# A change to a kernel

A Trainium2 kernel in Tile for eight cores. Each change is traced through the code before it is run; then its result is given, and at the end why.

## The inputs

From the reference program:

~~~python
D_MODEL = 1024
BATCH = 1
SEQ = 512
DEPTH = 2
CHUNK = 64
Q_BLOCK = 128
N_MIXERS = 2
N_CONV_LAYERS = (DEPTH + 1) // 2
N_ATTN_LAYERS = DEPTH // 2
CONV_WIDTH = 31
N_HEADS = 8
HEAD_DIM = D_MODEL // N_HEADS // 2
V_DIM = 2 * HEAD_DIM
N_GROUPS = 4
EXPERTS_PER_GROUP = 8
N_EXPERTS = N_GROUPS * EXPERTS_PER_GROUP
TOP_K = 2
D_EXPERT = D_MODEL // 2
ROW_BLOCK = 256
EPS = 1e-6
kernel_name = "hybrid_conv_diffattn_hmoe"
_drawn_inputs = setup_float32
def setup_float32(seed: int = 0) -> dict:
    key = jax.random.key(0)
    ks = iter(jax.random.split(key, 32))
    f32 = jnp.float32
    def nrm(shape, scale):
        return jax.random.normal(next(ks), shape, f32) * scale
    def gain(shape):
        return 1.0 + nrm(shape, 0.02)
    D, NC, NA = D_MODEL, N_CONV_LAYERS, N_ATTN_LAYERS
    return {
        "x": nrm((BATCH, SEQ, D), 1.0),
        "norm1_g": gain((DEPTH, D)),
        "norm2_g": gain((DEPTH, D)),
        "conv_w_in": nrm((NC, D, 2 * D), D ** -0.5),
        "conv_b_in": nrm((NC, 2 * D), 0.02),
        "conv_dw": nrm((NC, CONV_WIDTH, D), CONV_WIDTH ** -0.5),
        "conv_dw_b": nrm((NC, D), 0.02),
        "conv_ln_g": gain((NC, D)),
        "conv_ln_b": nrm((NC, D), 0.02),
        "conv_w_out": nrm((NC, D, D), D ** -0.5),
        "conv_b_out": nrm((NC, D), 0.02),
        "attn_w_qkv": nrm((NA, D, 3 * D), D ** -0.5),
        "attn_q_g": gain((NA, HEAD_DIM)),
        "attn_k_g": gain((NA, HEAD_DIM)),
        "attn_lq1": nrm((NA, HEAD_DIM), 0.1),
        "attn_lk1": nrm((NA, HEAD_DIM), 0.1),
        "attn_lq2": nrm((NA, HEAD_DIM), 0.1),
        "attn_lk2": nrm((NA, HEAD_DIM), 0.1),
        "attn_subln_g": gain((NA, V_DIM)),
        "attn_w_o": nrm((NA, D, D), D ** -0.5),
        "moe_w_grp": nrm((DEPTH, D, N_GROUPS), D ** -0.5),
        "moe_b_grp": nrm((DEPTH, N_GROUPS), 0.01),
        "moe_w_exp": nrm((DEPTH, D, N_EXPERTS), D ** -0.5),
        "moe_b_exp": nrm((DEPTH, N_EXPERTS), 0.01),
        "moe_w1": nrm((DEPTH, N_EXPERTS, D, D_EXPERT), D ** -0.5),
        "moe_w3": nrm((DEPTH, N_EXPERTS, D, D_EXPERT), D ** -0.5),
        "moe_w2": nrm((DEPTH, N_EXPERTS, D_EXPERT, D), D_EXPERT ** -0.5),
    }
def setup_float32(seed=0):
    import zlib
    import numpy as np
    out = dict(_drawn_inputs(seed))
    spreads = {}
    factors = {'attn_q_g': 4.045,
     'attn_k_g': 3.078,
     'attn_lq1': 5.234,
     'attn_subln_g': 2.832,
     'moe_b_grp': 8.0,
     'moe_b_exp': 3.95}
    for name, (base, spread) in spreads.items():
        noise = np.random.default_rng([zlib.crc32(name.encode()), seed]).standard_normal(out[name].shape)
        drawn = base * np.exp(spread * noise) if base else spread * noise
        out[name] = __import__('jax').numpy.asarray(drawn.astype(out[name].dtype))
    for name, factor in factors.items():
        out[name] = (out[name] * factor).astype(out[name].dtype)
    return out
def setup_inputs():
    return {k: jnp.asarray(v).astype(jnp.bfloat16) for k, v in setup_float32(0).items()}
~~~

## The kernel

This version passes the check below. Parts that the changes do not touch are left out, as marked.

~~~python
import math
import concourse.bass as bass
import concourse.tile as tile
from concourse import mybir
from concourse.kernels.custom_comms.mesh import (
    tile_mesh_allgather_device,
    tile_mesh_alltoall_device,
)
F32 = mybir.dt.float32
BF = mybir.dt.bfloat16
FH = mybir.dt.float16
I32 = mybir.dt.int32
AF = mybir.ActivationFunctionType
OP = mybir.AluOpType
AX = mybir.AxisListType
E8 = ("core_a", "core_b", "hbm")
GROUPS = [list(range(8))]
EPS = 1e-6
LAM_INIT = 0.8 - 0.6 * math.exp(-0.3)
ENGINES = [getattr(mybir.EngineType, n) for n in ("Pool", "Activation", "PE", "DVE", "SP")]
CW = 31
NDVE = 8
CAP = 64
D = 1024
K8 = 8
def input_shard_spec():
    return {
        "moe_w1": (None, E8, None, None),
        "moe_w3": (None, E8, None, None),
        "moe_w2": (None, E8, None, None),
        "conv_dw": (None, None, E8),
        "conv_dw_b": (None, E8),
    }
SET_EXP = "natural_log_exp_and_others"
SET_SILU = "silu_and_others"
SET_SIG = "sigmoid_and_others"
class Act:
    def __init__(self, tc):
        self.tc, self.nc = tc, tc.nc
        self.since, self.pre = [], None
    def _order(self, a, b):
        self.tc.add_manual_dep(
            a.ins,
            b.ins.name,
            mybir.DependencyInfo(mybir.DependencyClass.NoSync, mybir.DependencyReason.DATA),
            reason="activation table",
        )
    def table(self, name):
        i = self.nc.scalar.preload_act_table_set(name)
        for p in self.since + ([self.pre] if self.pre is not None else []):
            self._order(i, p)
        self.since, self.pre = [], i
    def fence(self):
        self.since, self.pre = [], None
    def _add(self, i):
        if self.pre is not None:
            self._order(i, self.pre)
        self.since.append(i)
        return i
    def activation(self, *a, **k):
        return self._add(self.nc.scalar.activation(*a, **k))
    def copy(self, *a, **k):
        return self._add(self.nc.scalar.copy(*a, **k))
class Kern:
    def __init__(self, tc, ins, outs):
        self.tc, self.nc, self.ins, self.out = tc, tc.nc, ins, outs[0]
        self.act = Act(tc)
        self.wq = []
    def ps(self, shape, dt=F32, name="p"):
        return self.psA.tile(shape, dt, tag="p", name=name)
    def pss(self, shape, dt=F32, name="s"):
        return self.psB.tile(shape, dt, tag="s", bufs=1, name=name)
    def rstd(self, out, ss, n):
        nc = self.nc
        lt = self.tmp.tile(list(out.shape), F32, tag="lnt%d" % out.free_size(), name="lnt")
        self.act.activation(lt[:], ss, AF.Ln, bias=self.eps[: out.shape[0], :], scale=1.0 / n)
        self.act.activation(out, lt[:], AF.Exp, scale=-0.5)
    def warm(self, src, n, after=None):
        for i in range(n):
            m = self.nc.tensor.matmul(self.wps[:, 0 : src.free_size()], self.ones128[:], src, start=True, stop=True)
            if after is not None:
                self.order(m, after)
    def order(self, a, b):
        self.tc.add_manual_dep(
            a.ins,
            b.ins.name,
            mybir.DependencyInfo(mybir.DependencyClass.NoSync, mybir.DependencyReason.DATA),
            reason="order",
        )
    def build(self):
        tc, nc, ins = self.tc, self.nc, self.ins
        from contextlib import ExitStack
        with ExitStack() as st:
            P = lambda name, bufs: st.enter_context(tc.sbuf_pool(name=name, bufs=bufs))
# ... lines 95 to 100 left out
            self.wps = self.psB.tile([128, 512], F32, tag="warm", name="wps")
# ... lines 102 to 106 left out
    def setup(self):
        tc, nc, ins = self.tc, self.nc, self.ins
        c = self.const
        scr = self.wpool.tile([128, 12288], BF, tag="w", name="scr")
# ... lines 111 to 113 left out
        sa = self.big.tile([128, 4096], BF, tag="a8", bufs=1, name="sa")
        sb = self.big.tile([128, 4096], BF, tag="b8", bufs=1, name="sb")
# ... lines 116 to 122 left out
        self.junk = self.big.tile([128, 2, D], BF, tag="xg", name="junk")
# ... lines 124 to 127 left out
        def ident(dt, name):
            t = c.tile([128, 128], dt, name=name)
            nc.gpsimd.memset(t[:], 1.0)
            nc.gpsimd.affine_select(
                out=t[:], in_=t[:], compare_op=OP.is_equal, fill=0.0, base=0, pattern=[[-1, 128]], channel_multiplier=1
            )
            return t
        self.ones128 = c.tile([128, 128], BF, name="ones128")
        nc.vector.memset(self.ones128[:], 1.0 / 128)
        self.zero = c.tile([128, 512], BF, name="zero")
        nc.vector.memset(self.zero[:], 0.0)
        self.warm(self.zero[:], 5)
        self.id_bf = ident(BF, "id_bf")
        rows = self.rows = c.tile([128, 128], BF, name="rows")
        rowb = self.rowb = c.tile([128, 128], BF, name="rowb")
        nc.vector.memset(rows[:], 0.0)
        nc.vector.memset(rowb[:], 0.0)
        r = lambda ap: ap.rearrange("(k p) -> k p", p=128)
        g = nc.gpsimd
        a = nc.scalar
        a.dma_start(out=rows[0:8, :], in_=r(ins["norm1_g"][0, :]))
        a.dma_start(out=rows[26:57, :], in_=ins["conv_dw"][0, :, :])
        a.dma_start(out=rows[57:58, :], in_=ins["conv_dw_b"][0:1, :])
        nc.sync.dma_start(out=rowb[24:25, :], in_=ins["conv_b_in"][0:1, bass.ds(pid * 128, 128)])
        nc.sync.dma_start(out=rowb[25:26, :], in_=ins["conv_b_in"][0:1, bass.ds(pid * 128 + 1024, 128)])
        self.id_f = ident(F32, "id_f")
        g.dma_start(out=rowb[8:16, :], in_=r(ins["conv_ln_g"][0, :]))
        g.dma_start(out=rowb[16:24, :], in_=r(ins["conv_ln_b"][0, :]))
        for i in range(2):
            g.dma_start(out=rowb[58:59, i * 64 : i * 64 + 64], in_=ins["attn_q_g"][0:1, :])
            g.dma_start(out=rowb[59:60, i * 64 : i * 64 + 64], in_=ins["attn_k_g"][0:1, :])
        g.dma_start(out=rowb[60:61, :], in_=ins["attn_subln_g"][0:1, :])
        self.w_in = self.big.tile([128, K8, 256], BF, tag="Y", name="w_in")
        wv = ins["conv_w_in"][0].rearrange("(k p) n -> p k n", p=128)
        pida = nc.scalar.partition_id()
        nc.scalar.dma_start(out=self.w_in[:, :, 128:256], in_=wv[:, :, bass.ds(pida * 128 + 1024, 128)])
        nc.scalar.dma_start(out=self.w_in[:, :, 0:128], in_=wv[:, :, bass.ds(pida * 128, 128)])
        self.xo = c.tile([128, 512], BF, name="xo")
        for h in range(2):
# ... lines 167 to 170 left out
        self.w_out = self.big.tile([128, K8, D], BF, tag="wo", name="w_out")
        for k in range(K8):
            self.wload(self.w_out[:, k, :], ins["conv_w_out"][0, k * 128 : k * 128 + 128, :])
        def bc(vec, name):
            t = c.tile([128, 512], BF, name=name)
            for h in range(2):
                nc.gpsimd.dma_start(
                    out=t[h * 64 : h * 64 + 64, :],
                    in_=vec[:, h * 512 : h * 512 + 512].to_broadcast([64, 512]),
                )
            return t
        self.b_out = bc(ins["conv_b_out"][0:1, :], "b_out")
        self.g2 = [bc(ins["norm2_g"][l : l + 1, :], "g2_%d" % l) for l in range(2)]
        self.g1 = bc(ins["norm1_g"][1:2, :], "g1")
        self.wr, self.br = [], []
        for l in range(2):
            w = c.tile([128, K8, 36], BF, name="wr%d" % l)
            nc.gpsimd.dma_start(out=w[:, :, 0:4], in_=ins["moe_w_grp"][l].rearrange("(k p) n -> p k n", p=128))
            nc.gpsimd.dma_start(out=w[:, :, 4:36], in_=ins["moe_w_exp"][l].rearrange("(k p) n -> p k n", p=128))
            b = c.tile([128, 36], BF, name="br%d" % l)
            nc.gpsimd.dma_start(out=b[:, 0:4], in_=ins["moe_b_grp"][l : l + 1, :].to_broadcast([128, 4]))
            nc.gpsimd.dma_start(out=b[:, 4:36], in_=ins["moe_b_exp"][l : l + 1, :].to_broadcast([128, 32]))
            self.wr.append(w)
            self.br.append(b)
        lv = c.tile([128, 4, 64], BF, name="lv")
        for i, n in enumerate(["attn_lq1", "attn_lk1", "attn_lq2", "attn_lk2"]):
            nc.gpsimd.dma_start(out=lv[:, i, :], in_=ins[n][0:1, :].to_broadcast([128, 64]))
        self.lv = lv
        self.wqkv = c.tile([128, K8, 384], BF, name="wqkv")
        self.eps = c.tile([128, 1], F32, name="eps")
        nc.vector.memset(self.eps[:], EPS)
        self.mean_w = c.tile([128, 128], BF, name="mean_w")
        nc.vector.memset(self.mean_w[:], 1.0 / 1024)
        self.id_h = ident(FH, "id_h")
        self.ones_f = c.tile([128, 128], F32, name="ones_f")
        nc.vector.memset(self.ones_f[:], 1.0)
        self.msq_w = c.tile([128, 128], BF, name="msq_w")
        nc.vector.memset(self.msq_w[:], 0.25)
        self.pair = c.tile([128, 128], F32, name="pair")
        idf = self.id_f
        nc.vector.tensor_copy(self.pair[:], idf[:])
        nc.vector.tensor_copy(self.pair[0:64, 64:128], idf[0:64, 0:64])
        nc.vector.tensor_copy(self.pair[64:128, 0:64], idf[64:128, 64:128])
        self.E = c.tile([128, 64], BF, name="E")
        for p0 in (0, 64):
            nc.vector.tensor_copy(self.E[p0 : p0 + 64, :], idf[p0 : p0 + 64, p0 : p0 + 64])
        self.U = c.tile([128, 128], BF, name="U")
        self.ones0 = c.tile([128, 128], BF, name="ones0")
        nc.gpsimd.memset(self.U[:], 1.0)
        for h in range(2):
            s = self.U[:, h * 64 : h * 64 + 64]
            nc.gpsimd.affine_select(
                out=s, in_=s, compare_op=OP.is_ge, fill=0.0, base=-1, pattern=[[1, 64]], channel_multiplier=-1
            )
        nc.vector.memset(self.ones0[0:64, :], 1.0)
        nc.vector.memset(self.ones0[64:128, :], 0.0)
        self.blk64 = c.tile([128, 128], BF, name="blk64")
# ... lines 228 to 230 left out
        self.iota1 = c.tile([128, CAP], FH, name="iota1")
        nc.gpsimd.iota(self.iota1[:], [[1, CAP]], base=1, channel_multiplier=0, allow_small_or_imprecise_dtypes=True)
        self.mL = c.tile([128, 128], BF, name="mL")
        self.mR = c.tile([128, 64], BF, name="mR")
        nc.gpsimd.memset(self.mL[:], 0.0)
        for c0 in range(2):
            nc.gpsimd.memset(self.mL[c0 * 64 : c0 * 64 + 1, 0:64], 1.0)
        nc.gpsimd.memset(self.mR[:], -1e30)
    def wload(self, out, in_, after=None):
        i = self.nc.sync.dma_start(out=out, in_=in_)
        if after is not None:
            self.tc.add_manual_dep(
# ... lines 243 to 247 left out
        elif len(self.wq) >= 4:
            self.tc.add_manual_dep(
# ... lines 250 to 255 left out
    def load_experts(self, l):
        ins = self.ins
        res = []
        for e in range(4):
            w = self.wpool.tile([128, 12288], BF, tag="w", name="w%d%d" % (l, e))
# ... lines 261 to 264 left out
        def chunks():
            for e in range(4):
                for wt, n, step in zip(res[e], ("moe_w1", "moe_w3", "moe_w2"), (2, 2, 1)):
                    src = ins[n][l, e].rearrange("(k p) f -> p k f", p=128)
                    for k in range(0, wt.shape[1], step):
                        after = yield
                        self.wload(wt[:, k : k + step, :], src[:, k : k + step, :], after)
        it = chunks()
        next(it)
        return res, it
    def issue(self, it, n, after=None):
        for _ in range(n):
            try:
                it.send(after)
            except StopIteration:
                return
            after = None
    def conv(self):
        tc, nc, ins = self.tc, self.nc, self.ins
        c, tmp = self.const, self.tmp
# ... lines 285 to 291 left out
        tp = self.pss([128, 128], BF, name="tp")
        lastt = nc.tensor.transpose(tp[:], self.rows[:], self.id_bf[:])
        cols = self.cols = c.tile([128, 128], F32, name="cols")
# ... lines 295 to 301 left out
        NPE = CW - NDVE
        tap2 = c.tile([128, 2, NPE, 2], BF, name="tap2")
# ... lines 304 to 312 left out
        ss = c.tile([128, 4], F32, name="ssx")
        rs = c.tile([128, 4], F32, name="rsx")
        for t in range(4):
            i = self.act.activation(self.junk[:, t % 2, :], self.x_all[:, t, :], AF.Square, accum_out=ss[:, t : t + 1])
            if t == 3:
                self.order(i, self.whi_last)
        self.rstd(rs[:], ss[:], D)
        pa = self.ps([128, 512], name="pa")
        pg = self.ps([128, 512], name="pg")
        for k in range(K8):
            if k == 4:
                prs = self.ps([128, 512], name="prs")
                rr4 = tmp.tile([128, 4, 128], F32, tag="f512", bufs=4, name="rr4")
                for t in range(4):
                    rr = rr4[:, t, :]
                    nc.vector.tensor_scalar(rr, self.ones_f[:], rs[:, t : t + 1], None, op0=OP.mult)
                    lastp = nc.tensor.matmul(
                        prs[:, t * 128 : t * 128 + 128], rr, self.id_f[:], start=True, stop=True, skip_group_check=True
                    )
            for i, w in enumerate((whi, wlo)):
                st = dict(start=k == 0 and i == 0, stop=k == 7 and i == 1)
                nc.tensor.matmul(pg[:], w[:, k, 128:256], xT[:, k, :], **st)
                lastp = nc.tensor.matmul(pa[:], w[:, k, 0:128], xT[:, k, :], **st)
        self.dg = self.big.tile([128, 2 * NPE, 64], BF, tag="pp", name="dg")
        nc.vector.tensor_tensor(
            self.dg[:].rearrange("p n (a b) -> p n a b", b=2),
            self.E[:].rearrange("p (a b) -> p a b", b=2).unsqueeze(1).to_broadcast([128, 2 * NPE, 32, 2]),
            tap2[:].rearrange("p h j b -> p (h j) b").unsqueeze(2).to_broadcast([128, 2 * NPE, 32, 2]),
            op=OP.mult,
        )
        tp = self.pss([128, 128], BF, name="tpb")
        nc.tensor.transpose(tp[:], self.rowb[:], self.id_bf[:])
        colb = c.tile([128, 128], F32, name="colb")
        nc.vector.tensor_copy(colb[:], tp[:])
        self.c_lng = colb[:, 8:16]
        self.c_lnb = colb[:, 16:24]
        self.qg = c.tile([128, 1], F32, name="qg")
        nc.vector.tensor_scalar(self.qg[:], colb[:, 58:59], 0.125, None, op0=OP.mult)
        self.kg = colb[:, 59:60]
        self.sg = c.tile([128, 1], F32, name="sg")
        nc.vector.tensor_scalar(self.sg[:], colb[:, 60:61], 1.0 - LAM_INIT, None, op0=OP.mult)
        rsb = tmp.tile([128, 512], F32, tag="f512", bufs=4, name="rsb")
        self.act.copy(rsb[:], prs[:])
        self.act.table(SET_SIG)
        self.warm(self.zero[:], 16, lastp)
        gv = tmp.tile([128, 512], F32, tag="f512", bufs=4, name="gv")
        av = tmp.tile([128, 512], F32, tag="f512", bufs=4, name="av")
        sg = tmp.tile([128, 512], F32, tag="f512", bufs=4, name="sg")
        PAD = CW - 1
# ... lines 362 to 365 left out
        for q in range(2):
            sl = slice(q * 256, q * 256 + 256)
            su = slice(PAD + q * 256, PAD + q * 256 + 256)
            nc.vector.tensor_tensor(gv[:, sl], pg[:, sl], rsb[:, sl], op=OP.mult)
            self.act.activation(sg[:, sl], gv[:, sl], AF.Sigmoid, bias=colb[:, 25:26])
            nc.vector.tensor_tensor(av[:, sl], pa[:, sl], rsb[:, sl], op=OP.mult)
            nc.vector.scalar_tensor_tensor(
                u32[:, su], av[:, sl], colb[:, 24:25], sg[:, sl], op0=OP.add, op1=OP.mult
            )
            lo, hi = slice(0, 64), slice(64, 128)
            self.act.copy(uA[lo, su], u32[lo, su])
            self.act.copy(uB[hi, su], u32[hi, su])
            nc.vector.tensor_tensor(uA[hi, su], u32[lo, su], uA[lo, su], op=OP.subtract)
            nc.gpsimd.tensor_tensor(uB[lo, su], u32[hi, su], uB[hi, su], op=OP.subtract)
        acc = tmp.tile([128, 512], F32, tag="f512", bufs=4, name="acc")
        nc.vector.tensor_scalar(
            acc[:], u32[:, 0:512], self.cols[:, 26:27], self.cols[:, 57:58], op0=OP.mult, op1=OP.add
        )
        for j in range(1, NDVE):
            nc.vector.scalar_tensor_tensor(
                acc[:], u32[:, j : j + 512], self.cols[:, 26 + j : 27 + j], acc[:], op0=OP.mult, op1=OP.add
            )
        pc = self.ps([128, 512], name="pc")
        for j in range(NDVE, CW):
            for hh, u in enumerate((uA, uB)):
                nc.tensor.matmul(
                    pc[hh * 64 : hh * 64 + 64, :],
# ... lines 393 to 412 left out
        mean = tmp.tile([128, 64], F32, tag="mean", bufs=1, name="mean")
        nm2 = tmp.tile([128, 64], F32, tag="nm2", bufs=1, name="nm2")
        var = tmp.tile([128, 64], F32, tag="var", bufs=1, name="var")
        rl = tmp.tile([128, 64], F32, tag="rl", bufs=1, name="rl")
# ... lines 417 to 419 left out
        lt = tmp.tile([128, 64], F32, tag="lt64", bufs=1, name="lt64")
# ... lines 421 to 424 left out
        z = tmp.tile([128, 8, 64], F32, tag="f512", bufs=4, name="z")
        bt = lambda t: t.unsqueeze(1).to_broadcast([128, 8, 64])
        bk = lambda t: t.unsqueeze(2).to_broadcast([128, 8, 64])
        nc.vector.tensor_tensor(z[:], vr[:], bt(mean[:]), op=OP.subtract)
        nc.gpsimd.tensor_tensor(z[:], z[:], bk(self.c_lng), op=OP.mult)
        s32 = tmp.tile([128, 8, 64], F32, tag="f512", bufs=4, name="s32")
        shi, slo = self.shi, self.slo
        py = self.ps([128, 512], name="py")
        for q in range(2):
            sl = slice(q * 4, q * 4 + 4)
            bt4 = lambda t: t.unsqueeze(1).to_broadcast([128, 4, 64])
            bk4 = lambda t: t.unsqueeze(2).to_broadcast([128, 4, 64])
            nc.vector.tensor_tensor(z[:, sl, :], z[:, sl, :], bt4(rl[:]), op=OP.mult)
            nc.vector.tensor_tensor(z[:, sl, :], z[:, sl, :], bk4(self.c_lnb[:, sl]), op=OP.add)
            self.act.activation(s32[:, sl, :], z[:, sl, :], AF.Silu)
            self.act.copy(shi[:, sl, :], s32[:, sl, :])
            nc.vector.tensor_tensor(slo[:, sl, :], s32[:, sl, :], shi[:, sl, :], op=OP.subtract)
        self.act.table(SET_EXP)
        self.proj(py, [shi, slo], self.w_out)
        xb = tmp.tile([128, 512], F32, tag="f512", bufs=4, name="xb")
        nc.gpsimd.tensor_tensor(xb[:], self.xo[:], self.b_out[:], op=OP.add)
        self.xr = c.tile([128, 512], F32, name="xr")
        for i in range(2):
            cs = slice(i * 256, i * 256 + 256)
            nc.vector.tensor_tensor(self.xr[:, cs], py[:, cs], xb[:, cs], op=OP.add)
    def proj(self, py, parts, w):
        nc = self.nc
        n, first = len(parts), None
        for k in range(8):
            for i, s in enumerate(parts):
                for h in range(2):
                    m = nc.tensor.matmul(
                        py[h * 64 : h * 64 + 64, :],
                        s[:, k, :],
                        w[:, k, h * 512 : h * 512 + 512],
                        start=k == 0 and i == 0,
                        stop=k == 7 and i == n - 1,
                        skip_group_check=True,
                    )
                    first = first or m
        return first
    def norm_own(self, g, name, lo=False):
        nc, tmp = self.nc, self.tmp
        ss = tmp.tile([128, 2], F32, tag="ss1", name="ss1")
        junk = tmp.tile([128, 512], BF, tag="junk5", bufs=1, name="junk5")
        pt = self.pss([128, 1], name="pt")
        for i in range(2):
            cs = slice(i * 256, i * 256 + 256)
            self.act.activation(junk[:, cs], self.xr[:, cs], AF.Square, accum_out=ss[:, i : i + 1])
        for i in range(2):
            nc.tensor.matmul(pt[:], self.pair[:], ss[:, i : i + 1], start=i == 0, stop=i == 1)
        rs = tmp.tile([128, 1], F32, tag="rs1", name="rs1")
        self.rstd(rs[:], pt[:], D)
        h = tmp.tile([128, 512], FH, tag="hown", bufs=1, name=name)
        if not lo:
            nc.vector.scalar_tensor_tensor(h[:], self.xr[:], rs[:], g[:], op0=OP.mult, op1=OP.mult)
            return h, None
        h32 = tmp.tile([128, 512], F32, tag="f512", bufs=4, name="h32")
        nc.vector.scalar_tensor_tensor(h[:], self.xr[:], rs[:], g[:], op0=OP.mult, op1=OP.mult)
        nc.vector.scalar_tensor_tensor(h32[:], self.xr[:], rs[:], g[:], op0=OP.mult, op1=OP.mult)
        hl = tmp.tile([128, 512], FH, tag="hlo", bufs=1, name="hl")
        nc.vector.tensor_tensor(hl[:], h32[:], h[:], op=OP.subtract)
        return h, hl
    def own_T(self, h):
        nc = self.nc
        tp = self.ps([128, 4, 128], FH, name="tph")
        for j in range(4):
            nc.tensor.transpose(tp[:, j, :], h[:, j * 128 : j * 128 + 128], self.id_h[:])
        hT = self.tmp.tile([128, 4, 128], FH, tag="hTo", bufs=1, name="hTo")
        nc.vector.tensor_copy(hT[:], tp[:])
        return hT
    def route(self, l, hs):
        nc, tmp = self.nc, self.tmp
        T = lambda n, w=1: tmp.tile([128, w], F32, tag=n, name=n, bufs=1)
        pl = self.pss([128, 36], name="pl")
        for i, h in enumerate(hs):
            tp = self.ps([128, 4, 128], FH, name="tph")
            for j in range(4):
                nc.tensor.transpose(tp[:, j, :], h[:, j * 128 : j * 128 + 128], self.id_h[:])
            hd = tmp.tile([128, 8, 64], FH, tag="hd", bufs=2, name="hd")
            for d in range(2):
                ot, it = hd[:, d * 4 : d * 4 + 4, :], tp[:, :, d * 64 : d * 64 + 64]
                if d:
                    self.act.copy(ot, it)
                else:
                    nc.vector.tensor_copy(ot, it)
            for k in range(8):
                for d in range(2):
                    nc.tensor.matmul(
                        pl[d * 64 : d * 64 + 64, :],
                        hd[:, k, :],
                        self.wr[l][:, k, :],
                        start=k == 0 and i == 0,
                        stop=k == 7 and i == len(hs) - 1,
                        skip_group_check=True,
                    )
        self.warm(hd[:].rearrange("p k t -> p (k t)"), 9)
        lg = T("lg", 36)
        nc.vector.tensor_tensor(lg[:], pl[:], self.br[l][:], op=OP.add)
        gm, ngm = T("gm"), T("ngm")
        nc.vector.reduce_max(gm[:], lg[:, 0:4], axis=AX.X)
        nc.vector.tensor_scalar(ngm[:], gm[:], -1.0, None, op0=OP.mult)
        ge, gs = T("ge", 4), T("gs")
        self.act.activation(ge[:], lg[:, 0:4], AF.Exp, bias=ngm[:], accum_out=gs[:])
        pen = T("pen", 4)
        nc.vector.tensor_scalar(pen[:], lg[:, 0:4], gm[:], 1e30, op0=OP.is_ge, op1=OP.mult)
        ml = T("ml", 32)
        nc.vector.scalar_tensor_tensor(
            ml[:].rearrange("p (g e) -> p g e", g=4),
            pen[:].unsqueeze(2).to_broadcast([128, 4, 8]),
            -1e30,
            lg[:, 4:36].rearrange("p (g e) -> p g e", g=4),
            op0=OP.add,
            op1=OP.add,
        )
        m8 = T("m8", 8)
        nc.vector.max(m8[:], ml[:])
        nm1 = T("nm1")
        nc.vector.tensor_scalar(nm1[:], m8[:, 0:1], -1.0, None, op0=OP.mult)
        ex = T("ex", 32)
        self.act.activation(ex[:], ml[:], AF.Exp, bias=nm1[:])
        exm, sm = T("exm", 32), T("sm")
        nc.vector.scalar_tensor_tensor(
            exm[:], ml[:], m8[:, 1:2], ex[:], op0=OP.is_ge, op1=OP.mult, accum_out=sm[:]
        )
        den, rden = T("den"), T("rden")
        nc.vector.tensor_tensor(den[:], sm[:], gs[:], op=OP.mult)
        nc.vector.reciprocal(rden[:], den[:])
        gates = T("gates", 32)
        nc.vector.tensor_scalar(gates[:], exm[:], rden[:], None, op0=OP.mult)
        return gates
    def onehot(self, pos2, n, name):
        nc = self.nc
        P = self.big.tile([128, n, CAP], FH, tag="pp", name="P" + name)
        step = n // 2
        for i in range(0, n, step):
            self.last_eq = nc.vector.tensor_tensor(
                P[:, i : i + step, :].rearrange("p n (a b) -> p n a b", b=2),
                pos2[:, i : i + step, :].unsqueeze(2).to_broadcast([128, step, CAP // 2, 2]),
                self.iota1[:].rearrange("p (a b) -> p a b", b=2).unsqueeze(1).to_broadcast([128, step, CAP // 2, 2]),
                op=OP.is_equal,
            )
        return P
    def moe(self, l):
        tc, nc, ins = self.tc, self.nc, self.ins
        c, tmp = self.const, self.tmp
        if l == 0:
            W, it = self.load_experts(l)
            self.issue(it, 99)
        else:
            W = self.W1
        h, hl = self.norm_own(self.g2[l], "h2", lo=l == 0)
        hall = self.big.tile([128, 8, 512], FH, tag="a8", bufs=1, name="hall")
        tile_mesh_allgather_device(tc, hall[:], h[:], "R p f -> S p R f", replica_groups=GROUPS)
        gates = self.route(l, [h] if hl is None else [h, hl])
        gr = tmp.tile([128, 8, 4], F32, tag="gr", bufs=1, name="gr")
        tile_mesh_alltoall_device(tc, gr[:], gates[:].rearrange("p (s e) -> p s e", s=8), replica_groups=GROUPS, stream="gates")
        self.act.table(SET_SILU)
        m = tmp.tile([128, 8, 4], BF, tag="m", bufs=1, name="m")
        nc.vector.tensor_scalar(m[:], gr[:], 0.0, None, op0=OP.is_gt)
        pp = self.pss([128, 8, 4], name="pp")
        nc.tensor.matmul(pp[:], self.U[:], m[:], start=True, stop=False, skip_group_check=True)
        for s in range(1, 8):
            nc.tensor.matmul(
                pp[:, s:8, :], self.ones0[:], m[:, 0 : 8 - s, :], start=False, stop=s == 7, skip_group_check=True
            )
        posm = tmp.tile([128, 32], F32, tag="posm", bufs=1, name="posm")
        pos2 = tmp.tile([128, 32, 2], FH, tag="pos2", bufs=1, name="pos2")
        flat = lambda t: t[:].rearrange("p r e -> p (r e)")
        nc.vector.scalar_tensor_tensor(posm[:], flat(pp), 1.0, flat(m), op0=OP.add, op1=OP.mult)
        nc.vector.tensor_copy(pos2[:], posm[:].unsqueeze(2).to_broadcast([128, 32, 2]))
        P = self.onehot(pos2, 32, "m")
        gate = self.last_eq
        grh = tmp.tile([64, 8, 4], FH, tag="grh", bufs=1, name="grh")
        nc.vector.tensor_copy(grh[:], gr[0:64, :, :])
        pn = self.pss([128, 4], name="pn")
        for r in range(8):
            nc.tensor.matmul(pn[:], self.ones0[:], m[:, r, :], start=r == 0, stop=r == 7)
        cf = tmp.tile([1, 12], F32, tag="cf", bufs=1, name="cf")
        ci = tmp.tile([1, 5], I32, tag="ci", bufs=1, name="ci")
        cmpj = tmp.tile([1, 4, 7], F32, tag="cmpj", bufs=1, name="cmpj")
        thr = self.thr
        nc.vector.tensor_tensor(
            cmpj[:], pn[0:1, :].unsqueeze(2).to_broadcast([1, 4, 7]), thr[:].unsqueeze(1).to_broadcast([1, 4, 7]), op=OP.is_gt
        )
        nc.vector.reduce_sum(cf[:, 0:4], cmpj[:], axis=AX.X)
        nc.vector.reduce_sum(cf[:, 5:6], cf[:, 0:4], axis=AX.X)
        nc.vector.tensor_scalar(cf[:, 6:7], cf[:, 5:6], 1.0, 5.0, op0=OP.is_gt, op1=OP.mult)
        nc.vector.scalar_tensor_tensor(
# ... lines 614 to 618 left out
        xg = self.big.tile([128, 8, 4, CAP], FH, tag="xg", name="xg")
        self.gather(hall, P4, 4, xg)
        if l == 0:
            wq = ins["attn_w_qkv"][0].rearrange("(k p) n -> p k n", p=128)
            for a in range(3):
                self.wload(
                    self.wqkv[:, :, a * 128 : a * 128 + 128],
                    wq[:, :, bass.ds(self.pid * 128 + a * 1024, 128)],
                    after=gate if a == 0 else None,
                )
            self.w_o = self.big.tile([128, K8, D], BF, tag="wo", name="w_o")
            for k in range(K8):
                self.wload(self.w_o[:, k, :], ins["attn_w_o"][0, k * 128 : k * 128 + 128, :])
        GT = self.big.tile([128, 2, 8, 64], FH, tag="GT", name="GT")
        gps = self.pss([128, 2, 4], name="gps")
        gsl = tmp.tile([128, 2], F32, tag="gsl", bufs=1, name="gsl")
        Y = self.big.tile([128, 2, D], BF, tag="Y", name="Y")
        for ep in range(2):
            hid = []
            for e in (2 * ep, 2 * ep + 1):
                hid.append(self.ffn_in(W[e], lambda k, e=e: xg[:, k, e, :]))
                if e == 2:
                    case = nc.values_load(ci[0:1, 4:5], min_val=0, max_val=5)
                    tc.switch_hint({en: case for en in ENGINES}, 6, label="rounds%d" % l)
            pair = lambda r: P4[0:64, r, ep * 128 : ep * 128 + 128]
            tp = self.ps([128, 8, 64], FH, name="tpg")
            for r in range(8):
                nc.tensor.transpose(tp[:, r, :], pair(r), self.id_h[0:64, 0:64])
                nc.tensor.matmul(
                    gps[:, ep, :], pair(r), grh[:, r, :], start=r == 0, stop=r == 7, skip_group_check=True
                )
            nc.vector.tensor_copy(GT[:, ep, :, :], tp[:])
            for i in range(2):
                sl = slice(i * 64, i * 64 + 64)
                nc.vector.tensor_copy(gsl[sl, ep : ep + 1], gps[sl, ep, 2 * ep + i : 2 * ep + i + 1])
            yp = [self.ps([128, 512], name="yp%d" % h2) for h2 in range(2)]
            for f in range(4):
                for h2 in range(2):
                    for i in range(2):
                        nc.tensor.matmul(
                            yp[h2][i * 64 : i * 64 + 64, :],
                            hid[i][:, f, :],
                            W[2 * ep + i][2][:, f, h2 * 512 : h2 * 512 + 512],
                            start=f == 0,
                            stop=f == 3,
                            skip_group_check=True,
                        )
            g1 = gsl[:, ep : ep + 1]
            nc.vector.tensor_scalar(Y[:, ep, 0:512], yp[0][:], g1, None, op0=OP.mult)
            self.act.activation(Y[:, ep, 512:1024], yp[1][:], AF.Copy, scale=g1)
        part = self.big.tile([128, 8, 512], BF, tag="b8", bufs=1, name="part")
        self.act.fence()
        for arm in tc.Switch(case, 6, hint="rounds%d" % l):
            extra = None
            if 1 <= arm <= 4:
                extra = self.extra_round(W, arm - 1, posm, grh, hall)
            self.combine(GT, Y, extra, part)
            self.warm(part[:, 7, :], 6)
            if arm == 5:
                for e in range(4):
                    nv = nc.values_load(ci[0:1, e : e + 1], min_val=0, max_val=7)
                    with tc.For_i(0, nv, 1) as _:
                        self.combine(None, None, self.extra_round(W, e, posm, grh, hall), part)
        self.act.fence()
        if l == 0:
            one = tmp.tile([1, 1], F32, tag="one", bufs=1, name="one")
            self.act.copy(one[:], part[0:1, 0, 0:1])
            self.act.table(SET_EXP)
        recv = self.big.tile([128, 8, 512], BF, tag="a8", bufs=1, name="recv")
        nh = 2
        w = 512 // nh
        for c0 in range(nh):
            cs = slice(c0 * w, c0 * w + w)
            tile_mesh_alltoall_device(
                tc, recv[:, :, cs], part[:, :, cs], replica_groups=GROUPS, stream="sum%d" % c0
            )
        for c0 in range(nh):
            cs = slice(c0 * w, c0 * w + w)
            pr = self.ps([128, w], name="pr")
            for r in range(8):
                nc.tensor.matmul(pr[:], self.id_bf[:], recv[:, r, cs], start=r == 0, stop=r == 7)
            if l == 0:
                i = nc.vector.tensor_tensor(self.xr[:, cs], self.xr[:, cs], pr[:], op=OP.add)
                if c0 == 1:
                    self.W1, self.it1 = self.load_experts(1)
                    self.issue(self.it1, 3, i)
                    self.warm(recv[:, 7, :], 2)
            else:
                self.finish(c0, w, pr)
    def gather(self, hall, P, ne, xg):
        nc = self.nc
        n = ne * CAP
        for j in range(4):
            pgs = [self.ps([128, n], name="pgt%d" % h2) for h2 in range(2)]
            for r in range(8):
                for h2 in range(2):
# ... lines 715 to 724 left out
    def ffn_in(self, We, xk):
        nc, tmp = self.nc, self.tmp
# ... lines 727 to 739 left out
        sl = tmp.tile([128, 4, CAP], F32, tag="sl", name="sl")
        self.act.activation(sl[:], pf[:, 0, :, :], AF.Silu)
        hid = tmp.tile([128, 4, CAP], BF, tag="hid", bufs=4, name="hid")
        nc.vector.tensor_tensor(hid[:], sl[:], pf[:, 1, :, :], op=OP.mult)
        return hid
    def extra_round(self, W, e, posm, grh, hall):
        nc, tmp = self.nc, self.tmp
        pe = posm[:].rearrange("p (r e) -> p r e", e=4)[:, :, e]
        nc.vector.tensor_scalar(pe, pe, -float(CAP), None, op0=OP.add)
        pos2 = tmp.tile([128, 8, 2], FH, tag="posx", bufs=1, name="posx")
        nc.vector.tensor_copy(pos2[:], pe.unsqueeze(2).to_broadcast([128, 8, 2]))
        P = self.onehot(pos2, 8, "x")
        xg = self.big.tile([128, 8, 1, CAP], FH, tag="xg", name="xgx")
        self.gather(hall, P, 1, xg)
        hid = self.ffn_in(W[e], lambda k: xg[:, k, 0, :])
        GT = tmp.tile([128, 8, 64], FH, tag="GTx", bufs=1, name="GTx")
        nc.gpsimd.memset(GT[64:128], 0.0)
        tp = self.ps([64, 8, 64], FH, name="tpgx")
        gps = self.pss([64, 1], name="gpsx")
        for r in range(8):
            nc.tensor.transpose(tp[:, r, :], P[0:64, r, :], self.id_h[0:64, 0:64])
            nc.tensor.matmul(gps[:], P[0:64, r, :], grh[:, r, e : e + 1], start=r == 0, stop=r == 7, skip_group_check=True)
        nc.vector.tensor_copy(GT[0:64], tp[:])
        g1 = tmp.tile([64, 1], F32, tag="gslx", bufs=1, name="gslx")
        nc.vector.tensor_copy(g1[:], gps[:])
        Y = tmp.tile([128, D], BF, tag="Yx", bufs=1, name="Yx")
        nc.gpsimd.memset(Y[64:128], 0.0)
        for h2 in range(2):
            yp = self.ps([64, 512], name="ypx")
            for f in range(4):
                nc.tensor.matmul(
                    yp[:], hid[:, f, :], W[e][2][:, f, h2 * 512 : h2 * 512 + 512], start=f == 0, stop=f == 3
                )
            if h2:
                self.act.activation(Y[0:64, 512:1024], yp[:], AF.Copy, scale=g1[:])
            else:
                nc.vector.tensor_scalar(Y[0:64, 0:512], yp[:], g1[:], None, op0=OP.mult)
        return GT, Y
    def combine(self, GT, Y, extra, part):
        nc = self.nc
        ops = []
        if GT is None:
            ops.append((None, None))
        else:
            ops += [(GT[:, ep], Y[:, ep]) for ep in range(2)]
        if extra is not None:
            ops.append((extra[0], extra[1]))
        for s in range(8):
            po = self.ps([128, 512], name="po")
            for i, (g, y) in enumerate(ops):
                st = dict(start=i == 0, stop=i == len(ops) - 1, skip_group_check=True)
                if g is None:
                    nc.tensor.matmul(po[:], self.id_bf[:], part[:, s, :], **st)
                    continue
                for h2 in range(2):
                    nc.tensor.matmul(
                        po[h2 * 64 : h2 * 64 + 64, :], g[:, s, :], y[:, h2 * 512 : h2 * 512 + 512], **st
                    )
            if s % 2:
                self.act.copy(part[:, s, :], po[:])
            else:
                nc.vector.tensor_copy(part[:, s, :], po[:])
    def attn(self):
        tc, nc, ins = self.tc, self.nc, self.ins
        c, tmp = self.const, self.tmp
        T = lambda n, w=1: tmp.tile([128, w], F32, tag=n, name=n)
        lp = tmp.tile([128, 64], F32, tag="lp", name="lp")
# ... lines 807 to 819 left out
        hTa = self.big.tile([128, 8, 4, 2, 64], FH, tag="a8", bufs=1, name="hTa")
# ... lines 821 to 827 left out
        qT = c.tile([128, 512], FH, name="qT")
        kT = c.tile([128, 512], FH, name="kT")
        v = c.tile([128, 4, 128], FH, name="v")
        pk = self.ps([128, 512], name="pk")
        pq = self.ps([128, 512], name="pq")
        sk = tmp.tile([128, 512], BF, tag="sqq", name="sk")
        sq = tmp.tile([128, 512], BF, tag="sqq", name="sq")
        first = None
        def mm(p, a, k):
            return nc.tensor.matmul(
                p[:],
                self.wqkv[:, k, a * 128 : a * 128 + 128],
                hTa[:, :, k % 4, k // 4, :],
                start=k == 0,
                stop=k == 7,
                skip_group_check=True,
            )
        def norm(p, sqs, dst, g, cs):
            n = cs.stop - cs.start
            pss = self.ps([128, n], name="pssq")
            nc.tensor.matmul(pss[:], self.blk64[:], sqs[:, cs], start=True, stop=True)
            rq = tmp.tile([128, n], F32, tag="f512", bufs=4, name="rq")
            self.act.activation(rq[:], pss[:], AF.Ln, bias=self.eps[:])
            self.act.activation(rq[:], rq[:], AF.Exp, scale=-0.5)
            nc.vector.scalar_tensor_tensor(dst[:, cs], p[:, cs], g, rq[:], op0=OP.mult, op1=OP.mult)
# ... lines 853 to 877 left out
        osend = self.big.tile([128, 8, 64], FH, tag="os", name="osend")
        def scores(b):
            n = 128 * (b + 1)
            pr = []
            for cc in range(2):
# ... lines 883 to 892 left out
                p = tmp.tile([128, 512], FH, tag="p%d" % cc, name="p%d" % cc)
# ... lines 894 to 897 left out
        def mix(b, pr):
            dws = []
            for cc, (p, rsum) in enumerate(pr):
                w = T("w%d" % cc)
                nc.vector.reciprocal(w[:], rsum[:])
                dw = tmp.tile([128, 128], FH, tag="dw%d" % cc, name="dw%d" % cc)
# ... lines 904 to 919 left out
            aT = tmp.tile([128, 4, 128], FH, tag="aT", name="aT")
# ... lines 921 to 925 left out
        def av(b, aT):
            po = self.ps([128, 128], name="poa")
            for i in range(b + 1):
                nc.tensor.matmul(po[:], v[:, i, :], aT[:, i, :], start=i == 0, stop=i == b)
            return po
        def subln(b, po):
            so = tmp.tile([128, 128], BF, tag="so", name="so")
            self.act.activation(so[:], po[:], AF.Square)
            pso = self.pss([128, 128], name="pso")
            nc.tensor.matmul(pso[:], self.ones128[:], so[:], start=True, stop=True)
            ro = tmp.tile([128, 128], F32, tag="ro", name="ro")
            self.act.activation(ro[:], pso[:], AF.Ln, bias=self.eps[:])
            self.act.activation(ro[:], ro[:], AF.Exp, scale=-0.5)
            nc.vector.scalar_tensor_tensor(
                osend[:, 2 * b : 2 * b + 2, :].rearrange("p s t -> p (s t)"), po[:], self.sg[:], ro[:], op0=OP.mult, op1=OP.mult
            )
# ... lines 942 to 958 left out
        orecv = self.big.tile([128, 8, 64], FH, tag="or", name="orecv")
        tile_mesh_alltoall_device(tc, orecv[:], osend[:], replica_groups=GROUPS)
        self.warm(osend[:].rearrange("p s t -> p (s t)"), 7)
        py = self.ps([128, 512], name="pyo")
# ... lines 963 to 966 left out
    def finish(self, c0, w, pr):
        tc, nc = self.tc, self.nc
        cs = slice(c0 * w, c0 * w + w)
        xo = self.tmp.tile([128, w], BF, tag="xout", bufs=2, name="xout%d" % c0)
        nc.vector.tensor_tensor(xo[:], self.xr[:, cs], pr[:], op=OP.add)
        if c0 == 0:
            self.xa = self.big.tile([128, 2, 8, 256], BF, tag="wo", name="xa")
# ... lines 974 to 980 left out
def kernel(tc: tile.TileContext, ins: dict, outs: list) -> None:
    nc = tc.nc
    k = Kern(tc, ins, outs)
    with tc.sbuf_pool(name="thr", bufs=1) as tp:
        k.thr = tp.tile([1, 7], F32, name="thr")
        nc.gpsimd.iota(k.thr[:], [[CAP, 7]], base=CAP, channel_multiplier=0, allow_small_or_imprecise_dtypes=True)
        k.build()
~~~

## The check

Each version is built for the chip and then run in the instruction-level simulator with its race detector on. The run must end, and the outputs must be finite and agree with the reference within bounds. A version can fail by a data race, a semaphore race, a deadlock, NaN or inf, wrong values, a read of memory that it has not written, or a refusal by the build. The simulator fills memory that was never written with NaN and refuses most reads of bytes that still belong to an earlier tile. Tile gives a tile its slot at its first write; tiles of one tag take their slots in the order in which the code first writes them, while other ready work may be reordered; a deadlock over slots is found when the kernel is built.

## Change 1, to the kernel above

~~~diff
--- before.py
+++ after.py
@@ -157,6 +157,8 @@
             g.dma_start(out=rowb[58:59, i * 64 : i * 64 + 64], in_=ins["attn_q_g"][0:1, :])
             g.dma_start(out=rowb[59:60, i * 64 : i * 64 + 64], in_=ins["attn_k_g"][0:1, :])
         g.dma_start(out=rowb[60:61, :], in_=ins["attn_subln_g"][0:1, :])
+        for l in range(2):
+            g.dma_start(out=rowb[64 + 8 * l : 72 + 8 * l, :], in_=r(ins["norm2_g"][l, :]))
         self.w_in = self.big.tile([128, K8, 256], BF, tag="Y", name="w_in")
         wv = ins["conv_w_in"][0].rearrange("(k p) n -> p k n", p=128)
         pida = nc.scalar.partition_id()
@@ -184,7 +186,7 @@
         self.g1 = bc(ins["norm1_g"][1:2, :], "g1")
         self.wr, self.br = [], []
         for l in range(2):
-            w = c.tile([128, K8, 36], BF, name="wr%d" % l)
+            w = self.tmp.tile([128, K8, 64], BF, tag=("hTo", "hown")[l], bufs=1, name="wr%d" % l)[:, :, 0:36]
             nc.gpsimd.dma_start(out=w[:, :, 0:4], in_=ins["moe_w_grp"][l].rearrange("(k p) n -> p k n", p=128))
             nc.gpsimd.dma_start(out=w[:, :, 4:36], in_=ins["moe_w_exp"][l].rearrange("(k p) n -> p k n", p=128))
             b = c.tile([128, 36], BF, name="br%d" % l)
@@ -351,6 +353,15 @@
         self.kg = colb[:, 59:60]
         self.sg = c.tile([128, 1], F32, name="sg")
         nc.vector.tensor_scalar(self.sg[:], colb[:, 60:61], 1.0 - LAM_INIT, None, op0=OP.mult)
+        for l in range(2):
+            w = c.tile([128, K8, 36], F32, name="wrg%d" % l)
+            nc.gpsimd.tensor_tensor(
+                w[:],
+                self.wr[l],
+                colb[:, 64 + 8 * l : 72 + 8 * l].unsqueeze(2).to_broadcast([128, K8, 36]),
+                op=OP.mult,
+            )
+            self.wr[l] = w
         rsb = tmp.tile([128, 512], F32, tag="f512", bufs=4, name="rsb")
         self.act.copy(rsb[:], prs[:])
         self.act.table(SET_SIG)
@@ -463,7 +474,7 @@
                     )
                     first = first or m
         return first
-    def norm_own(self, g, name, lo=False):
+    def norm_own(self, g, name):
         nc, tmp = self.nc, self.tmp
         ss = tmp.tile([128, 2], F32, tag="ss1", name="ss1")
         junk = tmp.tile([128, 512], BF, tag="junk5", bufs=1, name="junk5")
@@ -476,15 +487,8 @@
         rs = tmp.tile([128, 1], F32, tag="rs1", name="rs1")
         self.rstd(rs[:], pt[:], D)
         h = tmp.tile([128, 512], FH, tag="hown", bufs=1, name=name)
-        if not lo:
-            nc.vector.scalar_tensor_tensor(h[:], self.xr[:], rs[:], g[:], op0=OP.mult, op1=OP.mult)
-            return h, None
-        h32 = tmp.tile([128, 512], F32, tag="f512", bufs=4, name="h32")
         nc.vector.scalar_tensor_tensor(h[:], self.xr[:], rs[:], g[:], op0=OP.mult, op1=OP.mult)
-        nc.vector.scalar_tensor_tensor(h32[:], self.xr[:], rs[:], g[:], op0=OP.mult, op1=OP.mult)
-        hl = tmp.tile([128, 512], FH, tag="hlo", bufs=1, name="hl")
-        nc.vector.tensor_tensor(hl[:], h32[:], h[:], op=OP.subtract)
-        return h, hl
+        return h, rs
     def own_T(self, h):
         nc = self.nc
         tp = self.ps([128, 4, 128], FH, name="tph")
@@ -493,48 +497,48 @@
         hT = self.tmp.tile([128, 4, 128], FH, tag="hTo", bufs=1, name="hTo")
         nc.vector.tensor_copy(hT[:], tp[:])
         return hT
-    def route(self, l, hs):
+    def logits(self, l):
+        nc, tmp = self.nc, self.tmp
+        pl = self.pss([128, 36], name="pl")
+        hd = tmp.tile([128, 8, 64], F32, tag="hd", bufs=1, name="hd")
+        for j2 in range(2):
+            tp = self.ps([128, 2, 128], F32, name="tph")
+            for j in range(2):
+                c0 = (j2 * 2 + j) * 128
+                nc.tensor.transpose(tp[:, j, :], self.xr[:, c0 : c0 + 128], self.id_f[:])
+            for d in range(2):
+                ot, it = hd[:, d * 4 + j2 * 2 : d * 4 + j2 * 2 + 2, :], tp[:, :, d * 64 : d * 64 + 64]
+                nc.vector.tensor_copy(ot, it)
+        ks = (0, 1, 4, 5, 2, 3, 6, 7)
+        for k in ks:
+            for d in range(2):
+                nc.tensor.matmul(
+                    pl[d * 64 : d * 64 + 64, :],
+                    hd[:, k, :],
+                    self.wr[l][:, k, :],
+                    start=k == ks[0],
+                    stop=k == ks[-1],
+                    skip_group_check=True,
+                )
+        return pl
+    def route(self, l, pl, rs):
         nc, tmp = self.nc, self.tmp
         T = lambda n, w=1: tmp.tile([128, w], F32, tag=n, name=n, bufs=1)
-        pl = self.pss([128, 36], name="pl")
-        for i, h in enumerate(hs):
-            tp = self.ps([128, 4, 128], FH, name="tph")
-            for j in range(4):
-                nc.tensor.transpose(tp[:, j, :], h[:, j * 128 : j * 128 + 128], self.id_h[:])
-            hd = tmp.tile([128, 8, 64], FH, tag="hd", bufs=2, name="hd")
-            for d in range(2):
-                ot, it = hd[:, d * 4 : d * 4 + 4, :], tp[:, :, d * 64 : d * 64 + 64]
-                if d:
-                    self.act.copy(ot, it)
-                else:
-                    nc.vector.tensor_copy(ot, it)
-            for k in range(8):
-                for d in range(2):
-                    nc.tensor.matmul(
-                        pl[d * 64 : d * 64 + 64, :],
-                        hd[:, k, :],
-                        self.wr[l][:, k, :],
-                        start=k == 0 and i == 0,
-                        stop=k == 7 and i == len(hs) - 1,
-                        skip_group_check=True,
-                    )
-        self.warm(hd[:].rearrange("p k t -> p (k t)"), 9)
         lg = T("lg", 36)
-        nc.vector.tensor_tensor(lg[:], pl[:], self.br[l][:], op=OP.add)
-        gm, ngm = T("gm"), T("ngm")
-        nc.vector.reduce_max(gm[:], lg[:, 0:4], axis=AX.X)
-        nc.vector.tensor_scalar(ngm[:], gm[:], -1.0, None, op0=OP.mult)
+        nc.vector.scalar_tensor_tensor(lg[:], pl[:], rs[:], self.br[l][:], op0=OP.mult, op1=OP.add)
+        ngm = T("ngm")
+        nc.vector.reduce_max(ngm[:], lg[:, 0:4], axis=AX.X, negate=True)
+        pen = T("pen", 4)
+        nc.vector.tensor_scalar(pen[:], lg[:, 0:4], ngm[:], 0.0, op0=OP.add, op1=OP.is_lt)
         ge, gs = T("ge", 4), T("gs")
         self.act.activation(ge[:], lg[:, 0:4], AF.Exp, bias=ngm[:], accum_out=gs[:])
-        pen = T("pen", 4)
-        nc.vector.tensor_scalar(pen[:], lg[:, 0:4], gm[:], 1e30, op0=OP.is_ge, op1=OP.mult)
         ml = T("ml", 32)
         nc.vector.scalar_tensor_tensor(
             ml[:].rearrange("p (g e) -> p g e", g=4),
             pen[:].unsqueeze(2).to_broadcast([128, 4, 8]),
             -1e30,
             lg[:, 4:36].rearrange("p (g e) -> p g e", g=4),
-            op0=OP.add,
+            op0=OP.mult,
             op1=OP.add,
         )
         m8 = T("m8", 8)
@@ -547,11 +551,8 @@
         nc.vector.scalar_tensor_tensor(
             exm[:], ml[:], m8[:, 1:2], ex[:], op0=OP.is_ge, op1=OP.mult, accum_out=sm[:]
         )
-        den, rden = T("den"), T("rden")
-        nc.vector.tensor_tensor(den[:], sm[:], gs[:], op=OP.mult)
-        nc.vector.reciprocal(rden[:], den[:])
         gates = T("gates", 32)
-        nc.vector.tensor_scalar(gates[:], exm[:], rden[:], None, op0=OP.mult)
+        nc.vector.tensor_scalar(gates[:], exm[:], sm[:], gs[:], op0=OP.divide, op1=OP.divide)
         return gates
     def onehot(self, pos2, n, name):
         nc = self.nc
@@ -573,10 +574,12 @@
             self.issue(it, 99)
         else:
             W = self.W1
-        h, hl = self.norm_own(self.g2[l], "h2", lo=l == 0)
+        pl = self.logits(l)
+        h, rs = self.norm_own(self.g2[l], "h2")
         hall = self.big.tile([128, 8, 512], FH, tag="a8", bufs=1, name="hall")
         tile_mesh_allgather_device(tc, hall[:], h[:], "R p f -> S p R f", replica_groups=GROUPS)
-        gates = self.route(l, [h] if hl is None else [h, hl])
+        self.warm(h[:], 9)
+        gates = self.route(l, pl, rs)
         gr = tmp.tile([128, 8, 4], F32, tag="gr", bufs=1, name="gr")
         tile_mesh_alltoall_device(tc, gr[:], gates[:].rearrange("p (s e) -> p s e", s=8), replica_groups=GROUPS, stream="gates")
         self.act.table(SET_SILU)
@@ -591,8 +594,9 @@
         posm = tmp.tile([128, 32], F32, tag="posm", bufs=1, name="posm")
         pos2 = tmp.tile([128, 32, 2], FH, tag="pos2", bufs=1, name="pos2")
         flat = lambda t: t[:].rearrange("p r e -> p (r e)")
+        b2 = lambda t: flat(t).unsqueeze(2).to_broadcast([128, 32, 2])
+        nc.vector.scalar_tensor_tensor(pos2[:], b2(pp), 1.0, b2(m), op0=OP.add, op1=OP.mult)
         nc.vector.scalar_tensor_tensor(posm[:], flat(pp), 1.0, flat(m), op0=OP.add, op1=OP.mult)
-        nc.vector.tensor_copy(pos2[:], posm[:].unsqueeze(2).to_broadcast([128, 32, 2]))
         P = self.onehot(pos2, 32, "m")
         gate = self.last_eq
         grh = tmp.tile([64, 8, 4], FH, tag="grh", bufs=1, name="grh")
@@ -673,7 +677,6 @@
             if 1 <= arm <= 4:
                 extra = self.extra_round(W, arm - 1, posm, grh, hall)
             self.combine(GT, Y, extra, part)
-            self.warm(part[:, 7, :], 6)
             if arm == 5:
                 for e in range(4):
                     nv = nc.values_load(ci[0:1, e : e + 1], min_val=0, max_val=7)
~~~

### Trace

Step 1. The diff in order.
- setup: two gpsimd DMAs put `norm2_g` into `rowb` rows 64 to 79.
- setup: `wr0` and `wr1` leave the const pool for tmp tags `hTo` and `hown` (bufs=1), shape [128, 8, 64] BF, sliced to 36 columns.
- conv: two gpsimd multiplies make F32 `wrg0` and `wrg1` in const, and `self.wr[l]` is rebound.
- norm_own: the low-part branch and tag `hlo` go; it returns `h, rs`.
- logits: new, takes PSUM tag `s` for `pl`, tag `p` for `tph`, and `hd` as F32 with bufs=1.
- route: takes `pl` and `rs`; mask and gate arithmetic are shortened.
- moe: calls `logits`, then `norm_own`, then the allgather, `warm(h[:], 9)` and `route`; `pos2` is computed straight from `pp`.
- moe Switch: one `warm` is removed.

Step 2. The `rowb` rows. For l=0 the slice is `rowb[64:72]`, for l=1 it is `rowb[72:80]`; the source as (k p) -> k p is [8, 128], so the shapes match. The printed rows in use are 8 to 26 and 58 to 61, so nothing overlaps. `nc.vector.memset(rowb[:], 0.0)` comes earlier in program order and Tile tracks that write-after-write. The transpose into `tpb` comes after the DMAs, so `colb[p, 64+8l+k]` holds norm2_g[l, 128k+p]. The router weight tile holds row 128k+p at [p, k, :], so the gain meets its own row.

Step 3. Do the borrowed tags hold a live tile too long? Both tiles are [128, 8, 64] BF = 1024 bytes, the size of `hTo` ([128, 4, 128] FH) and `h` ([128, 512] FH). Writers are the setup DMAs over columns 0:4 and 4:36; the slice hides columns 36 to 63, which nothing reads. The only readers are the two multiplies in conv, which need `colb` only. The next `hown` writer is the first `norm_own`, after conv, so the slot is free by then without any dependence running backwards. The next printed `hTo` writer is `own_T`, after that again. Part of `build` is left out, so where the tmp pool is opened is not seen.

Step 4. The multiply on gpsimd: BF input, F32 broadcast input, F32 output, all in SBUF. The Trainium skill's PSUM page bars GpSimd from PSUM; none of these operands is there. `self.wr[l]` is already an access pattern and is passed bare, which is consistent.

Step 5. Indices in `logits`. `xr` row d*64+t, column c is feature 512d+c of token t. For j2=0, j=0 the transposed block is columns 0:128; for j2=1, j=1 it is 384:512. The copies go to hd slots d*4+j2*2 and the next one, so slot k=4d+j holds features 128k onward. The list `ks` covers 0 to 7 once; start falls on k=0 and stop on k=7. Each `tph` is 2*128*4 = 1024 bytes, inside a bank. Matmul operands are F32 against F32, and the F32 transpose writes F32. The two halves of `pl` occupy partitions 0 to 63 and 64 to 127, which are separate quadrants, so the two start flags do not clear each other.

Step 6. Who holds PSUM tag `s` now? `pss` is `self.psB.tile(shape, dt, tag="s", bufs=1, name=name)`: one slot. `logits` runs `pl = self.pss([128, 36], name="pl")` and its matmuls fill it, so the slot belongs to `pl`. The function returns `pl` unread. The next call is `norm_own`, which has `pt = self.pss([128, 1], name="pt")`, first written by `nc.tensor.matmul(pt[:], self.pair[:], ss[:, i : i + 1], start=i == 0, stop=i == 1)`. That first write needs the slot, hence the release of `pl`.

Step 7. When is `pl` released? Its last and only reader is in `route`: `nc.vector.scalar_tensor_tensor(lg[:], pl[:], rs[:], self.br[l][:], op0=OP.mult, op1=OP.add)`. That instruction also reads `rs`. `rs` is written by `self.rstd(rs[:], pt[:], D)`, whose Ln activation reads `pt`. The chain is: `pt` matmul waits for the release of `pl`; the release waits for `lg`; `lg` waits for `rs`; `rs` waits for `pt`. It closes on itself.

Step 8. Could reordering break the ring? Tiles of one tag get first writes in code order, so `pt` cannot precede `pl`. A different slot is not available: bufs=1, and `wps` uses its own tag `warm`. Before the change `pl` was allocated inside `route`, after `norm_own` had finished with `pt`, and its addition read no `rs`; that gap has gone. The ring is met at l=0, in the first moe, on every schedule.

Step 9. Can the build refuse something before the slots are scheduled? `lg` takes one PSUM tensor (`pl`), an SBUF scalar and an SBUF tensor. `pos2` reads PSUM `pp` and SBUF `m`; the output is FH in SBUF. Each stays within the one PSUM tensor input that the PSUM page allows VectorE. `warm(h[:], 9)` gives an FH moving operand of 512 columns, the same dtype and width as the old `hd` call. Space: const gains 2*(1152-576) = 1152 bytes; `hlo` gives back 1024 and `hd` keeps 2048, so growth is small.

Step 10. Remaining arithmetic. `pen` is 1 where lg minus the maximum is negative, times -1e30, so losing groups are masked and the winner gets 0. Dividing by `sm` and then `gs` equals the old reciprocal of their product. `pos2` is (pp+1)*m, the value copied before. The removed `warm(part[:, 7, :], 6)` only wrote `wps`. Values would survive if the schedule existed.

Step 11. The forecast ranks the slot ring first: certain, structural, and met when slots are assigned at build. No other fault turned up in the printed lines. A deadlock over tag `s` between `pl` and `pt` is expected.

Verdict before the run: it deadlocks (chance of passing: 2 in 100).

### Result

The version deadlocked.

~~~text
concourse.bass_interp.DeadlockException: Deadlock detected!
Tile recv_3440 (needed by I-3443, InstRemoteDMABroadcastHostgenTriggerAnt from custom_comms/mesh.py::135) is waiting for a slot of tag 'a8' of pool 'big' (bufs=1); all of that tag's slots are held by hall_682.
Tile pt_671 (needed by I-674, InstMatmult from kernel.py::486) is waiting for a slot of tag 's' of pool 'psB' (bufs=1); all of that tag's slots are held by pl_641.
If the tiles on a line above must be live at the same time, raise bufs= for their tag or give some of them another tag.
Core 0, ins I-675, InstMatmult from kernel.py::486 deadlocked waiting for instruction I-674, InstMatmult from kernel.py::486 to start in instruction I-675
Core 0, ins I-678, InstActivation from kernel.py::61 deadlocked waiting for instruction I-675, InstMatmult from kernel.py::486 to complete in instruction I-678
Core 0, ins I-679, InstActivation from kernel.py::61 deadlocked waiting for instruction I-678, InstActivation from kernel.py::61 to complete in instruction I-679
Core 0, ins I-681, InstTensorScalarPtr from kernel.py::490 deadlocked waiting for instruction I-679, InstActivation from kernel.py::61 to complete in instruction I-681
Core 0, ins I-687, InstRemoteDMABroadcastHostgenTriggerAnt from custom_comms/mesh.py::144 deadlocked waiting for instruction I-681, InstTensorScalarPtr from kernel.py::490 to complete in instruction I-687
Core 0, ins I-688, InstRemoteWaitInc from custom_comms/mesh.py::156 deadlocked waiting for instruction I-687, InstRemoteDMABroadcastHostgenTriggerAnt from custom_comms/mesh.py::144 to complete in instruction I-688
Core 0, ins I-689, InstMatmult from kernel.py::80 deadlocked waiting for instruction I-681, InstTensorScalarPtr from kernel.py::490 to complete in instruction I-689
Core 0, ins I-690, InstMatmult from kernel.py::80 deadlocked waiting for instruction I-681, InstTensorScalarPtr from kernel.py::490 to complete in instruction I-690
[cut]
~~~

## Trying a fix

Steps 6 to 8 found this: `pt_671`, needed by matmul I-674, waits for tag 's' (bufs=1), held by `pl_641`. The `recv_3440` line follows, since `hall_682` cannot retire. `pl` needs a slot outside 's'; tag 'p', which already serves `tph`, supplies it without a new tag.

~~~diff
--- before.py
+++ after.py
@@ -500,5 +500,5 @@
     def logits(self, l):
         nc, tmp = self.nc, self.tmp
-        pl = self.pss([128, 36], name="pl")
+        pl = self.ps([128, 36], name="pl")
         hd = tmp.tile([128, 8, 64], F32, tag="hd", bufs=1, name="hd")
         for j2 in range(2):
~~~

With `pl` in tag 'p', `pt` gets 's' at once, `rs` follows, and `lg` releases `pl`. Conv keeps `pa`, `pg` and `prs` live together, so 'p' has at least three slots, enough for two `tph` tiles and `pl`. No printed 'p' tile is first written between `pl` and `lg`, and no PSUM tag is added. The remaining risk is a fault that the deadlock hid, in the F32 router matmuls or the new VectorE forms. Chance of passing: 84 in 100.

The patched version stopped with an error in the simulator.

~~~text
concourse.bass_interp.WorkerFailure: Worker process crashed during simulation: 1 (exit code 1), 2 (exit code 1), 3 (exit code 1), 4 (exit code 1), 5 (exit code 1), 6 (exit code 1), 7 (exit code 1), 8 (exit code 1)
Worker 1 raised NotImplementedError: DVE TensorScalarPtr wait:S[DVE_88]>=88 out=[dt.float32@gates_718_set:[[32, 128], [1, 32]]] in=[dt.float32@exm_715_set:[[32, 128], [1, 32]], dt.float32@sm_716_set:[[1, 128], [1, 1]], dt.float32@gs_705_set:[[1, 128], [1, 1]]] op0=AluOpType.divide reverse0=False op1=AluOpType.divide reverse1=False apply_transpose=False is_tensor_scalar_addr=False is_scalar_tensor_tensor=False is_tensor_tensor_scan=False negate_second_output=False  update:S[DVE_88]++1 layer=timed_kernel: divide, divide has no VectorE implementation on trn2 (neuron-cc rejects it); use GpSimd
(The other workers' errors are in this exception's `raised`, and on stderr.)
~~~

### A second try, on top of the first

The first try's cause held: the slot ring is gone, and a second fault that it hid now shows. Workers 1 to 8 stop; worker 1's error is printed, the others' are not. Its instruction reads `exm_715`, `sm_716` and `gs_705`, writes `gates_718` and has divide as both ops. That is the line which the change put in `route`: `nc.vector.tensor_scalar(gates[:], exm[:], sm[:], gs[:], op0=OP.divide, op1=OP.divide)`. The message says VectorE has no implementation of that pair on trn2. Step 10 checked the quotient's value, not whether the engine offers the op. The repair must form exm/(sm*gs) from supported ops. Two reciprocals and one two-scalar multiply do so, keeping the fused last instruction on VectorE; the old kernel used both reciprocal and multiply there. No other printed line divides.

~~~diff
--- before.py
+++ after.py
@@ -553,5 +553,8 @@
         )
         gates = T("gates", 32)
-        nc.vector.tensor_scalar(gates[:], exm[:], sm[:], gs[:], op0=OP.divide, op1=OP.divide)
+        rsm, rgs = T("rsm"), T("rgs")
+        nc.vector.reciprocal(rgs[:], gs[:])
+        nc.vector.reciprocal(rsm[:], sm[:])
+        nc.vector.tensor_scalar(gates[:], exm[:], rsm[:], rgs[:], op0=OP.mult, op1=OP.mult)
         return gates
     def onehot(self, pos2, n, name):
~~~

Both sums include the exponential of the maximum, close to 1, so neither reciprocal can overflow; unselected experts stay exactly 0, which `m` needs. The two [128, 1] F32 tiles `rsm` and `rgs` take the place of the old `den` and `rden`. The error came after the new `lg`, `pen` and `ml` forms in `route`, so these are supported. What remains untried is the direct `pos2` computation, the final accuracy and the race detector on what runs after the divide. Chance of passing: 86 in 100.

The patched version passed the check.

The patch cures both faults for the check: the ring is gone, and the gates use ops that VectorE has. The direct `pos2` computation ran within bounds; no run tested a hunk alone, and the patched version was not run on a chip. Given up are a slot of tag `p`, held from `logits` to `lg`, and the shortened gate arithmetic: two reciprocals and a multiply, three instructions as before the change. Beside the first try's slot outside 's', the deadlock message offers a higher `bufs=` for the tag, which no run tried and for which no free PSUM bank was shown.

## Why change 1 failed

The deciding rule for the first fault is one slot with first writes in code order; it comes from the code's `bufs=1` and the stated check. There no reader of a tile can need a result that a later tile of its tag has to produce.

The second fault has a rule of its own, which the simulator's message states: on trn2, VectorE has no implementation of the divide pair in `tensor_scalar`. Until the change the gates were made with a multiply, a reciprocal and a multiply, so the missing op was not met.

On a chip. The build stops while the instructions are being ordered, so no program exists and nothing reaches a chip.

The trace in hindsight. The forecast was right about the deadlock. Step 7 decided it, after step 6 found the single slot of tag `s`. The trace did not foresee the `recv_3440` line, which is a consequence.

Step 11's "No other fault turned up in the printed lines" was false: the divide in the diff was a second fault, which the deadlock hid. Step 9 listed operands and spaces without testing `op0=OP.divide`, and step 10 treated the divide only as arithmetic, so its "Values would survive if the schedule existed" failed for that line. With reciprocals in its place, the patched version's outputs agreed within bounds.

Step 2's "8 to 26 and 58 to 61" quotes slice ends: the last printed `rowb` rows written there are 25 and 60, so its finding of no overlap stands. Step 3's order of `own_T` and the pool opening rest on left-out lines.

To carry over. When a change moves a tile's first write ahead of other first writes of its tag, or gives the tile a new reader, count the tag's slots and check whether any reader of the tile needs a result of a later tile that can get no other slot. When a change swaps an op, check that the engine has the new one.
